# A change to a kernel

A Trainium2 kernel in raw Bass. Each change is traced through the code before it is run; then its result is given, and at the end why.

## The inputs

From the reference program:

~~~python
D_MODEL = 1024
BATCH = 1
SEQ = 512
DEPTH = 1
CHUNK = 64
Q_BLOCK = 128
EPS = 1e-6
GLA_HEADS = 4
GLA_DK = D_MODEL // 2 // GLA_HEADS
GLA_DV = D_MODEL // GLA_HEADS
GLA_GATE_RANK = 16
GLA_GATE_TEMP = 16.0
DSA_HEADS = 8
DSA_HEAD_DIM = 128
IDX_HEADS = 8
IDX_DIM = 64
TOPK_MAX = 256
N_GROUPS = 4
EXPERTS_PER_GROUP = 8
N_EXPERTS = N_GROUPS * EXPERTS_PER_GROUP
TOP_K_EXPERTS = 2
EXPERT_HIDDEN = D_MODEL // 2
GLA_QK_W = GLA_HEADS * GLA_DK
GLA_V_W = GLA_HEADS * GLA_DV
DSA_W = DSA_HEADS * DSA_HEAD_DIM
IN_SPLITS = (GLA_QK_W, GLA_QK_W, GLA_V_W, GLA_GATE_RANK, GLA_V_W,
             DSA_W, DSA_W, DSA_W, IDX_HEADS * IDX_DIM, IDX_DIM, IDX_HEADS,
             D_MODEL, D_MODEL)
IN_WIDTH = sum(IN_SPLITS)
kernel_name = "hybrid_gla_dsa_hiermoe_block"
_drawn_inputs = setup_inputs
def setup_inputs(seed: int = 0) -> dict:
    key = jax.random.key(seed)
    ks = jax.random.split(key, 24)
    f32 = jnp.float32
    L, D, F = DEPTH, D_MODEL, EXPERT_HIDDEN
    def nrm(k, shape, scale):
        return jax.random.normal(k, shape, f32) * scale
    return {
        "x": nrm(ks[0], (BATCH, SEQ, D), 1.0),
        "norm1_g": 1.0 + nrm(ks[1], (L, D), 0.05),
        "w_in": nrm(ks[2], (L, D, IN_WIDTH), D ** -0.5),
        "gla_w_a2": nrm(ks[3], (L, GLA_GATE_RANK, GLA_QK_W), GLA_GATE_RANK ** -0.5),
        "gla_b_a": nrm(ks[4], (L, GLA_QK_W), 0.02),
        "gla_norm_g": 1.0 + nrm(ks[5], (L, GLA_DV), 0.05),
        "dsa_q_norm_g": 1.0 + nrm(ks[6], (L, DSA_HEAD_DIM), 0.05),
        "dsa_k_norm_g": 1.0 + nrm(ks[7], (L, DSA_HEAD_DIM), 0.05),
        "idx_k_ln_g": 1.0 + nrm(ks[8], (L, IDX_DIM), 0.05),
        "idx_k_ln_b": nrm(ks[9], (L, IDX_DIM), 0.02),
        "w_branch_gla": nrm(ks[10], (L, GLA_V_W, D), GLA_V_W ** -0.5),
        "w_branch_dsa": nrm(ks[11], (L, DSA_W, D), DSA_W ** -0.5),
        "w_out": nrm(ks[12], (L, D, D), D ** -0.5),
        "norm2_g": 1.0 + nrm(ks[13], (L, D), 0.05),
        "w_router_group": nrm(ks[14], (L, D, N_GROUPS), D ** -0.5),
        "b_router_group": nrm(ks[15], (L, N_GROUPS), 0.01),
        "w_router_expert": nrm(ks[16], (L, D, N_EXPERTS), D ** -0.5),
        "b_router_expert": nrm(ks[17], (L, N_EXPERTS), 0.01),
        "w_exp_gate": nrm(ks[18], (L, N_EXPERTS, D, F), D ** -0.5),
        "w_exp_up": nrm(ks[19], (L, N_EXPERTS, D, F), D ** -0.5),
        "w_exp_down": nrm(ks[20], (L, N_EXPERTS, F, D), F ** -0.5),
    }
def setup_inputs(seed=0):
    import zlib
    import numpy as np
    out = dict(_drawn_inputs(seed))
    spreads = {}
    factors = {'gla_b_a': 5.175,
     'dsa_q_norm_g': 3.841,
     'dsa_k_norm_g': 3.947,
     'idx_k_ln_b': 3.817,
     'b_router_group': 31.508,
     'b_router_expert': 5.509}
    for name, (base, spread) in spreads.items():
        noise = np.random.default_rng([zlib.crc32(name.encode()), seed]).standard_normal(out[name].shape)
        drawn = base * np.exp(spread * noise) if base else spread * noise
        out[name] = __import__('jax').numpy.asarray(drawn.astype(out[name].dtype))
    for name, factor in factors.items():
        out[name] = (out[name] * factor).astype(out[name].dtype)
    return out
~~~

## The kernel

This version passes the check below. Parts that the changes do not touch are left out, as marked.

~~~python
from contextlib import ExitStack
import numpy as np
import concourse.bass as bass
from concourse import mybir
ALU = mybir.AluOpType
ACT = mybir.ActivationFunctionType
F32 = mybir.dt.float32
F32R = mybir.dt.float32r
BF16 = mybir.dt.bfloat16
I32 = mybir.dt.int32
U32 = mybir.dt.uint32
AX = mybir.AxisListType.X
P = 128
CHUNK = 64
# ... lines 15 to 19 left out
WIDE = 64
NEG = -1.0e30
TAKEN = -3.0e38
PIECE = 4096
class Steps:
# ... lines 25 to 30 left out
    def settle(self, n=None):
        self.eng.wait_ge(self.sem, self.base + (self.n if n is None else n))
def encoder_block(nc, x, norm1_g, w_in, gla_w_a2, gla_b_a, gla_norm_g, dsa_q_norm_g, dsa_k_norm_g,
# ... lines 34 to 36 left out
    _, S, D = x.shape
# ... lines 38 to 43 left out
    ID = idx_k_ln_g.shape[1]
    G = w_router_group.shape[2]
    NE = w_router_expert.shape[2]
    EPG = NE // G
    F = w_exp_gate.shape[3]
    IH = (w_in.shape[2] - (2 * GH * DK + 2 * D + RANK + 3 * D + ID + 2 * D)) // (ID + 1)
    TOPK = min(TOPK_MAX, S // 4)
    T = S // P
    K = D // P
    NCH = S // CHUNK
    BLK = 512
    HALF = F // 2
# ... lines 56 to 63 left out
    PAIRS_E = NE // 2
    MAX_TILES = (S - 1) // SLOTS + 1
    xd = x[0].rearrange("(t p) d -> p t d", p=P)
    outd = out[0].rearrange("(t p) d -> p t d", p=P)
# ... lines 68 to 71 left out
    x2_rows = nc.dram_tensor("x2_rows", (S, D), F32).ap()
# ... lines 73 to 76 left out
    wdd = w_exp_down[0].rearrange("e (h p c) d -> e p h c d", h=2, c=2)
    with ExitStack() as ctx:
# ... lines 79 to 100 left out
        bank = [ctx.enter_context(nc.psum_tensor(f"bank{i}", [P, 512], F32)) for i in range(8)]
        def piece(i, n=1, words=None, off=0):
            return arena[:, i * PIECE + off:i * PIECE + off + (words or n * PIECE - off)]
        def piece_r(i, words=PIECE, off=0):
# ... lines 105 to 128 left out
        x2 = piece(10).rearrange("p (t d) -> p t d", t=T)
# ... lines 130 to 160 left out
        R = len(ring)
# ... lines 162 to 164 left out
        def wdn_half(e, h):
            return second_halves[e] if h == 1 and e < 2 else wdn[e % 3][:, h]
        def both_of(e):
            i, j = ring[2 * e % R], ring[(2 * e + 1) % R]
            a, b = min(i, j), max(i, j)
            both = arena[:, a * PIECE:(b + 1) * PIECE].rearrange("p (q w) -> p q w", w=PIECE)[:, ::(b - a), :]
            return both.rearrange("p q (k f) -> p q k f", k=K), int(i > j)
        def product_bank(e):
            return bank[{1: 6, NE - 1: 4}.get(e, 0)]
        def y_bank(e):
            return bank[{1: 3, NE - 1: 7}.get(e, 1)]
        def gate_half(e):
            return product_bank(e)[:, both_of(e)[1] * HALF:(both_of(e)[1] + 1) * HALF]
        def up_half(e):
            return product_bank(e)[:, (1 - both_of(e)[1]) * HALF:(2 - both_of(e)[1]) * HALF]
# ... lines 180 to 182 left out
        y_hi = [[piece_r(i, 512, at + 512 * hf) for hf in range(2)] for i, at in y_places]
        y_lo = [[piece_r(i, 512, at + 1024 + 512 * hf) for hf in range(2)] for i, at in y_places]
        pick = [piece_r(11, 512, at) for at in (3584, 1024)]
        m_pick = [piece_r(0, 512, 512 * hf) for hf in range(2)]
        m_scratch = piece(0, words=D, off=1024)
        rsg = m2(1024, 2 * TOP_E * T * NE).rearrange("p (k t v e) -> p k t v e", k=TOP_E, t=T, v=2)
        ident = sb("ident", [P, P])
        before = sb("before", [P, P], BF16)
# ... lines 191 to 193 left out
        eps = sb("eps", [P, 1])
        no_token = sb("no_token", [P, MORE, 2], I32)
        bias = [bias0, sb("bias1", [P, 2 * P]), bias2, sb("bias3", [P, 4 * P])]
        in_slot = bias[3][:, :].rearrange("p (t k r) -> p t k r", t=T, k=TOP_E)
# ... lines 198 to 204 stand in the diff
        lngb = sb("lngb", [ID, 2])
        wi = sb("wi", [P, T, IH])
        ms = sb("ms", [P, T])
        rs = sb("rs", [P, T])
# ... lines 209 to 224 left out
        slot_no = sb("slot_no", [P, WIDE])
# ... lines 226 to 246 left out
        idx_pair = sb("idx_pair", [P, PAIRS_E], I32)
        tok_pair = sb("tok_pair", [P, 2, PAIRS_E])
        row_more = sb("row_more", [P, 2], I32)
        tok_more = sb("tok_more", [P, 2])
        names = """setup_done g1_loaded wsm_loaded small_loaded ms_ready xn_ready xT_ready hT_hi_ready hT_lo_ready
# ... lines 252 to 254 left out
            qk_rms_ready qk_ready bias_ready a_ready a_abs a_exp la_ready suf_ready kd_ready kdec_ready
            ind_ready decay_ready kv_ready state_ready o_ready o_normed oT_ready AT_ready logit_ready
            lmax_ready prob_ready probn_ready pT_ready pT_evicted av_done BT_ready AT_used f_free f_ready mix_ready
            x_again low_mix_used x_out_ready x2_ready h2_ms x2_stored x2T_ps x2T_ready lg_ps lg_taken exps_in exps_out
# ... lines 259 to 265 stand in the diff
        wout_lo_ready = [sem(f"wout_lo_ready{i}") for i in range(2)]
        acc_free = [sem(f"acc_free{i}") for i in range(2)]
        x_loaded = [sem(f"x_loaded{i}") for i in range(T)]
        w_loaded = [sem(f"w_loaded{i}") for i in range(8)]
        wgu_loaded = [sem(f"wgu_loaded{i}") for i in range(R)]
        wdn_loaded = [sem(f"wdn_loaded{i}") for i in range(3)]
# ... lines 272 to 274 left out
        N_IQ, N_GQ, N_GK, N_GV, N_GR, N_Q, N_DV, N_SA, N_END = [
# ... lines 276 to 278 left out
        def pair_places(pair):
            b, second = divmod(pair, 2)
            if b in (B_GK, B_GV + 1, B_GR + 1):
                return 2 * 3 + second, 2 * 4 + second
            if b == B_DV:
                return 2 * 10 + 1 - second, 2 * 8 + 1 - second
            if pair == 2 * B_SA:
                return 2 * 5 + 1, 2 * 8
            return 2 * 1 + second, 2 * 2 + second
        def quarter(kind, q):
            at = pair_places(q // 2)[kind == w_hi]
            i, off = at // 2, at % 2 * PAIR
            return (piece(i, words=PAIR, off=off) if kind == w_raw else piece_r(i, PAIR, off)).rearrange(
# ... lines 292 to 305 left out
        split_behind = list(loads_behind)
# ... lines 307 to 309 left out
        ADMITTED = slice(P, S)
        def split_through(n):
            upto = n
            while upto < min(n + 4, Q_END - 1) and split_behind[upto + 1] <= n:
                upto += 1
            return upto
        SETUP_EPS, SETUP_WSM, SETUP_IDENT, SETUP_ALL, SETUP_TOKENS = 1, 2, 3, 4, 5
# ... lines 317 to 326 stand in the diff
        def wdn_loads(e):
            return 16 * (e // 3 + 3)
        def combined_in(e):
# ... lines 330 to 339 stand in the diff
        UNITS = H * T
        SMALL_DMAS = 9
        def first_rows_T(k):
            return bank[2 + k % 6][:, k // 6 * P:(k // 6 + 1) * P]
# ... lines 344 to 352 left out
        def _(sp):
# ... lines 354 to 359 left out
            with nc.allow_non_contiguous_dma(reason="a few narrow columns, once"):
# ... lines 361 to 363 left out
            with nc.allow_non_contiguous_dma(reason="a few narrow columns, once"):
# ... lines 365 to 402 left out
            for hf in range(2):
                sp.dma_start(wout_sb[hf], woutd[:, :, hf * BLK:(hf + 1) * BLK]).then_inc(s["wout_loaded"], 16)
# ... lines 405 to 409 left out
            def load_down(e):
                sp.dma_start(wdn[e % 3], wdd[e]).then_inc(wdn_loaded[e % 3], 16)
            def load_down_half(e, h, c=slice(0, 2)):
                sp.dma_start(wdn_half(e, h)[:, c, :], wdd[e][:, h, c, :]).then_inc(wdn_loaded[e % 3], 16)
# ... lines 414 to 421 left out
            sp.dma_start(x2, xd).then_inc(s["x_again"], 16)
            CHUNKS = slice(0, K), slice(0, K // 2), slice(K // 2, K)
            def load(u, ks=CHUNKS[0]):
# ... lines 425 to 428 left out
                sp.dma_start(w_place[u % R][:, ks, :], src[u // 2][:, ks, :]).then_inc(wgu_loaded[u % R], 16)
            def load_both(e, ks, u):
                sp.dma_start(w_place[2 * e % R][:, ks, :], wgd[e][:, ks, :]).then_inc(wgu_loaded[u % R], 16)
                sp.dma_start(w_place[(2 * e + 1) % R][:, ks, :], wud[e][:, ks, :]).then_inc(wgu_loaded[u % R], 16)
# ... lines 433 to 459 left out
            sp.wait_ge(s["gu_ready"], 1)
# ... lines 461 to 463 left out
            load(R + 2, CHUNKS[1])
            load(R + 3, CHUNKS[1])
            sp.wait_ge(s["gu_ready"], 2)
            load(R + 2, CHUNKS[2])
            load(R + 3, CHUNKS[2])
            for e in range(4, NE - 1):
                if e > 4:
                    sp.wait_ge(s["gu_ready"], e - 2)
# ... lines 472 to 478 left out
                if e == 4:
                    sp.wait_ge(s["y_ready"], 1)
                    load_down_half(3, 0)
                if e < NE - 2:
                    sp.wait_ge(s["y_ready"], e - 2)
                    if e == 4:
                        load_down_half(4, 0)
                    else:
                        load_down(e)
# ... lines 488 to 496 stand in the diff
                sp.wait_ge(s["y_ready"], NE)
                with sp.Fori(0, n_more) as t:
                    e = sp.value_load(own_i[0:1, bass.ds(t, 1)], min_val=0, max_val=NE - 1)
                    sp.wait_ge(s["y_ready"], t + NE)
                    sp.dma_start(w_place[0], expert(wgd, e)).then_inc(s["m_w"], 16)
# ... lines 502 to 510 stand in the diff
        @block.tensor
        def _(pe):
            mm, tr = nc.tensor.matmul, nc.tensor.transpose
# ... lines 514 to 516 left out
            def feature_pass(n, i):
# ... lines 518 to 523 left out
                cols = ADMITTED if n < N_GQ else slice(0, S)
                for k in range(K):
                    last = mm(bank[n % 2][:, cols], w[:, k, :], h[:, k, cols],
# ... lines 527 to 532 left out
            def token_tile(n):
                begin(n)
                b, t = divmod(n, 4)
# ... lines 536 to 602 left out
            def index_logits(u):
                i, h = u // IH + 1, u % IH
                n, half = (i + 1) * P, slice(h % 2 * ID, h % 2 * ID + ID)
# ... lines 606 to 620 left out
            for n in range(N_GV, N_GR):
# ... lines 622 to 628 left out
                elif t < T:
# ... lines 630 to 635 left out
                    mm(bank[3][:, :], suffix[:, :], g_log, start=True, stop=True).then_inc(s["suf_ready"], 1)
# ... lines 637 to 644 left out
            def mean_square(j):
# ... lines 646 to 649 left out
                mm(bank[2][:, :], mean_m[:, :], sq_lo[j % 2], start=False, stop=True).then_inc(s["qk_ms_ready"], 1)
            def pair_kv(t, two):
# ... lines 652 to 658 left out
                for h in (2 * two, 2 * two + 1):
                    for c in range(2):
                        rows = slice(c * CHUNK, (c + 1) * CHUNK)
# ... lines 662 to 665 left out
            def pair_out(t):
# ... lines 667 to 669 left out
                for h in range(GH):
                    for c in range(2):
                        rows = slice(c * CHUNK, (c + 1) * CHUNK)
# ... lines 673 to 810 left out
            PASSES = (HIGH, LOW_MIX, LOW_W), (LOW_MIX, LOW_W, HIGH)
            def out_pass(n, i, ks):
                hf, t = divmod(n, T)
                m, w = ((mix_hi, wout_hi[hf]), (mix_lo, wout_hi[hf]), (mix_hi, wout_lo[hf]))[i]
                first, last_one = i == PASSES[hf][0], i == PASSES[hf][-1]
# ... lines 816 to 853 left out
            def first_rows(t, ks=range(K)):
# ... lines 855 to 858 left out
                if t == 0:
                    pe.wait_ge(s["x2_ready"], 2 * T if K - 1 in ks else T + 1)
# ... lines 861 to 876 left out
            for j in range(T):
                last = mm(bank[3][:, 0:NE], ones_b[:, :], mask_b[:, j, :],
# ... lines 879 to 884 left out
            def slot_scales():
                pe.wait_ge(s["rsg_ready"], 1)
                for t in range(T):
                    for k in range(TOP_E):
                        for half in range(2):
                            last = mm(bank[2][half * WIDE:(half + 1) * WIDE, 0:2 * NE], in_slot[:, t, k, :],
# ... lines 891 to 893 left out
            def gather_transposes(b, done, ks=range(K)):
                for k in ks:
                    last = tr(bank[4 + k // 4 * 3][:, k % 4 * P:(k % 4 + 1) * P],
# ... lines 897 to 918 stand in the diff
                                  halves[k // 2][:, k % 2, hf * 512:(hf + 1) * 512], start=(k == 0), stop=(k == F // P - 1))
                last.then_inc(done, 1)
            def combine_tile(onto, picked, hi, lo, t, done):
                mm(onto, picked[:, t * P:(t + 1) * P], hi, start=True, stop=False)
                mm(onto, picked[:, t * P:(t + 1) * P], lo, start=False, stop=True).then_inc(done, 1)
            def combine(tiles):
                for c in tiles:
                    p, j = divmod(c, TILES)
                    hf, t = divmod(j, T)
                    if t == 0:
                        pe.wait_ge(s["pick_ready"], 2 * p + hf + 1)
                        pe.wait_ge(s["y_lo_ready"], 4 * p + 4 if hf else 4 * p + 3)
# ... lines 931 to 963 stand in the diff
                gather_transposes(p % 2, s["xg_T"], ks)
            def transposes_of(e):
                pe.wait_ge(s["hid_ready"], e + 1)
                hidden_transposes(s["hidT_ps"])
            def down_of(e):
                pe.wait_ge(s["hidT_ready"], e + 1)
# ... lines 970 to 976 stand in the diff
            for e in range(2):
# ... lines 978 to 1000 stand in the diff
                    pe.wait_ge(s["m_w"], t * 48 + 48)
                    pe.wait_ge(s["he_ready"], t + (NE + 1))
                    gate_up(bank[0], both_of(0)[0], 0, s["gu_ready"])
                    pe.wait_ge(s["hid_ready"], t + (NE + 1))
                    hidden_transposes(s["hidT_ps"])
                    pe.wait_ge(s["hidT_ready"], t + (NE + 1))
                    down(bank[1], [wdn[0][:, h] for h in range(2)], 0, s["y_ready"])
                    pe.wait_ge(s["y_lo_ready"], t * 2 + (2 * NE + 2))
                    pe.wait_ge(s["m_pick"], t * 2 + 2)
                    for j in range(TILES):
                        hf, i = divmod(j, T)
                        if j >= 3:
# ... lines 1013 to 1019 stand in the diff
            act.wait_ge(s["setup_done"], SETUP_EPS)
            A(orr[:, 0:1], eps[:, 0:1], ACT.Sqrt)
            def square_rows(i, t):
# ... lines 1023 to 1025 left out
            def root_rows(i, t):
                act.wait_ge(s["ms_ready"], i + 1)
                A(ms[:, t:t + 1], ms[:, t:t + 1], ACT.Sqrt, bias=eps[:, 0:1]).then_inc(s["rs_ready"], 1)
            for i, t in enumerate((*LATER, 0)):
                square_rows(i, t)
                root_rows(i, t)
            done = [1]
            def split_hi(upto):
                while done[0] <= min(upto, Q_END - 1):
                    q = done[0]
# ... lines 1036 to 1038 left out
                    A(quarter(w_hi, q), quarter(w_raw, q), ACT.Copy).then_inc(s["whi_ready"], 1)
                    done[0] += 1
# ... lines 1041 to 1050 left out
            A(wsm_hi, wsm, ACT.Copy).then_inc(s["wsm_hi_ready"], 1)
# ... lines 1052 to 1059 left out
            for c in range(4):
# ... lines 1061 to 1063 left out
                A(qiT[:, c, ADMITTED], bank[n % 2][:, ADMITTED], ACT.Copy).then_inc(acc_free[n % 2], 1)
# ... lines 1065 to 1067 left out
                if c == 3:
                    act.wait_ge(s["ki_norm_step"], KI_VAR)
                    A(ki_raw[0:ID, :], bank[6][0:ID, :], ACT.Sqrt, bias=eps[0:ID, 0:1]).then_inc(s["ki_std_ready"], 1)
            def evict_tokens(n, first, dst, func=ACT.Copy):
                half, t = divmod(n - first, T)
                act.wait_ge(s["acc_ready"], n + 1)
                A(dst[:, t, half * BLK:(half + 1) * BLK], bank[n % 2][:, :], func).then_inc(acc_free[n % 2], 1)
# ... lines 1075 to 1088 left out
            def gate_log(t):
                act.wait_ge(s["a_abs"], t + 1)
                A(g_log, g_abs, ACT.Exp).then_inc(s["act_s"], 1)
                act.wait_ge(s["act_s"], t + 1)
                A(g_abs, g_log, ACT.Ln, bias=one[:, 0:1]).then_inc(s["a_exp"], 1)
# ... lines 1094 to 1110 left out
            def root(j):
# ... lines 1112 to 1114 left out
                A(rms[j % 2], bank[2][:, :], ACT.Sqrt, bias=eps[:, 0:1]).then_inc(s["qk_rms_ready"], 1)
            def evict_out(t, hf):
                act.wait_ge(s["oT_ready"], 2 * t + hf + 1)
                A(AT[:, 4 * hf:4 * hf + 4, t * P:(t + 1) * P],
                  bank[7][:, :].rearrange("p (k t) -> p k t", k=4), ACT.Copy).then_inc(s["AT_ready"], 1)
            for j in range(2 * H):
# ... lines 1121 to 1127 left out
                A(sq_hi[j % 2], sq[j % 2], ACT.Copy).then_inc(s["qk_sq_ready"], 1)
# ... lines 1129 to 1133 left out
                if r == 2:
# ... lines 1135 to 1138 left out
                    last.then_inc(s["act_s"], 1)
                    act.wait_ge(s["act_s"], T + t + 1)
                    A(ors[:, t, :], oms[:, t, :], ACT.Sqrt, bias=eps[:, 0:1]).then_inc(s["ors_ready"], 1)
# ... lines 1142 to 1155 left out
            def hi_of(dst, src, k, done_):
                A(dst[:, k], src[:, k], ACT.Copy).then_inc(s[done_], 1)
# ... lines 1158 to 1163 left out
            def evict_probT(u):
# ... lines 1165 to 1168 left out
                A(probT[u % 2][:, 0:n], bank[4 + u % 2][:, 0:n], ACT.Copy).then_inc(s["pT_evicted"], 1)
            def evict_head(h):
                act.wait_ge(s["av_done"], T * (h + 1))
                A(BT[:, h, :], bank[6 + h % 2][:, :], ACT.Copy).then_inc(s["BT_ready"], 1)
# ... lines 1173 to 1203 left out
            rows = x2_rows.rearrange("(t p) d -> p t d", p=P)
# ... lines 1205 to 1210 left out
            def root_of_x2(t):
                act.wait_ge(s["h2_ms"], T + t + 2)
                A(ms[:, t:t + 1], ms[:, t:t + 1], ACT.Sqrt, bias=ms_first[:, t:t + 1]).then_inc(s["h2_rs"], 1)
            def evict_x2T(t, hf):
                act.wait_ge(s["x2T_ps"], T * hf + t + 1)
                A(x2T[:, 4 * hf:4 * hf + 4, t * P:(t + 1) * P],
                  bank[hf][:, :].rearrange("p (k t) -> p k t", k=4), ACT.Copy).then_inc(s["x2T_ready"], 1)
# ... lines 1218 to 1220 left out
            A(ms_first[:, :], ms_first[:, :], ACT.Identity, bias=eps[:, 0:1]).then_inc(s["h2_ms"], 1)
            act.dma_start(rows[:, :, 0:BLK], x2[:, :, 0:BLK]).then_inc(s["x2_stored"], 16)
            for t in range(T):
                evict_x2T(t, 0)
            for t in range(T):
                act.wait_ge(s["x2_ready"], T + t + 1)
                evict_x2T(t, 1)
                act.dma_start(rows[:, t, BLK:D], x2[:, t, BLK:D]).then_inc(s["x2_stored"], 16)
# ... lines 1229 to 1233 left out
            def high_parts(onto, b, q, done):
                for hf in range(2):
                    half = (hf + q) % 2
                    rows = slice(half * WIDE, (half + 1) * WIDE)
                    A(y_hi[b][hf][rows, :], onto[rows, :], ACT.Copy).then_inc(done, 1)
            act.wait_ge(s["slot_sc_ready"], 1)
# ... lines 1240 to 1258 stand in the diff
                with act.Fori(0, n_more) as t:
                    act.wait_ge(s["m_xg"], t * 16 + 16)
                    A(m_scratch[0:WIDE, :], xg[0][0:WIDE, :], ACT.Square, scale=float(D) ** -0.5,
                      accum_out=m_ms[0:WIDE, :]).then_inc(s["m_sq"], 1)
                    act.wait_ge(s["m_sq"], t + 1)
                    A(m_ms[0:WIDE, :], m_ms[0:WIDE, :], ACT.Sqrt, bias=eps[0:WIDE, 0:1]).then_inc(s["m_root"], 1)
                    act.wait_ge(s["gu_ready"], t + (NE + 1))
                    act.wait_ge(s["m_rs"], t * 3 + 3)
                    A(silu_g, gate_half(0), ACT.Silu, scale=m_sc[:, 0:1]).then_inc(s["silu_ready"], 1)
                    act.wait_ge(s["hidT_ps"], t + (NE + 1))
                    A(hidT, bank[5][:, 0:HALF].rearrange("p (c h s) -> p c h s", c=2, h=2), ACT.Copy)\
# ... lines 1270 to 1283 stand in the diff
            st = Steps(dve, s["dve_s"])
            st.did(V.memset(gate_in[0:GATE_LO, :].bitcast(F32), 1.0))
            st.did(V.memset(gate_in[GATE_LO:GATE_HI_AGAIN, :].bitcast(F32), 0.0))
            st.did(V.memset(gate_in[GATE_HI_AGAIN:GATE_ROWS, :].bitcast(F32), 1.0))
# ... lines 1288 to 1292 left out
            def lo_of_rows(n, k, cols, picture):
                dve.wait_ge(s["hT_hi_ready"], n + k + 1)
                V.scalar_tensor_tensor(hT_lo[:, k, cols], picture, g1c[:, k:k + 1],
                                       hT_hi[:, k, cols].bitcast(F32), ALU.mult, ALU.subtract)\
                    .then_inc(s["hT_lo_ready"], 1)
            for i, t in enumerate(LATER):
# ... lines 1299 to 1304 left out
            V.tensor_tensor(wsm_lo, wsm, wsm_hi.bitcast(F32), ALU.subtract).then_inc(s["wsm_lo_ready"], 1)
            for k in range(K):
                lo_of_rows(K, k, slice(0, P), first_rows_T(k))
# ... lines 1308 to 1335 left out
            for i in range(1, T):
                n = (i + 1) * P
                for h in range(IH):
# ... lines 1339 to 1342 left out
                    else:
                        dve.wait_ge(s["relu_used"], u)
                        V.scalar_tensor_tensor(bias[i][:, :], relu[u % 2][:, 0:n], wi[:, i, h:h + 1],
                                               bias[i][:, :], ALU.mult, ALU.add).then_inc(s["relu_used"], 1)
# ... lines 1347 to 1371 left out
            for t in range(T):
                dve.wait_ge(s["a_exp"], t + 1)
                st.settle()
                V.tensor_tensor(g_log, g_min, g_abs, ALU.subtract).then_inc(s["la_ready"], 1)
# ... lines 1376 to 1411 left out
            for n in range(N_GR, N_Q):
                half, t = divmod(n - N_GR, T)
# ... lines 1414 to 1477 left out
            V.engine_nop().then_inc(s["f_free"], 1)
# ... lines 1479 to 1494 left out
            for k in range(K):
                dve.wait_ge(s["wout_hi_ready"], k + 1)
                V.tensor_tensor(wout_lo[0][:, k, :], wout_sb[0][:, k, :], wout_hi[0][:, k, :].bitcast(F32),
                                ALU.subtract).then_inc(wout_lo_ready[0], 1)
            dve.wait_ge(s["x_again"], 16)
            def add(n):
                hf, t = divmod(n, T)
                dve.wait_ge(s["x_out_ready"], n + 1)
                V.tensor_tensor(x2[:, t, hf * BLK:(hf + 1) * BLK], bank[4 + n % 4][:, :],
                                x2[:, t, hf * BLK:(hf + 1) * BLK], ALU.add).then_inc(s["x2_ready"], 1)
# ... lines 1505 to 1559 left out
            def evict_gathered(q, done, g2=g2w):
# ... lines 1561 to 1565 left out
                last.then_inc(done, 1)
# ... lines 1567 to 1583 left out
            V.engine_nop().then_inc(s["exps_in"], 1)
# ... lines 1585 to 1656 left out
            def add_tile(j, picture):
                hf, t = divmod(j, T)
                return V.tensor_tensor(x2[:, t, hf * BLK:(hf + 1) * BLK], picture,
                                       x2[:, t, hf * BLK:(hf + 1) * BLK], ALU.add)
            def add_combined(tiles):
                for c in tiles:
                    dve.wait_ge(s["comb_ps"], c + 1)
                    if c >= TILES:
                        dve.wait_ge(s["x_added"], c - TILES + 1)
                    add_tile(c % TILES, bank[COMB_BANKS[c % 3]][:, :]).then_inc(s["x_added"], 1)
            def pick_tokens(p):
# ... lines 1668 to 1673 stand in the diff
                V.tensor_tensor(y_lo[b][hf][rows, :], onto[rows, :], y_hi[b][hf][rows, :].bitcast(F32), ALU.subtract)\
                    .then_inc(done, 1)
            def gated(e):
                dve.wait_ge(s["silu_ready"], e + 1)
                if e in (1, NE - 1):
                    dve.wait_ge(s["hidT_ps"], e)
                V.scalar_tensor_tensor(hid, up_half(e), slot_sc[:, 1, e:e + 1], silu_g,
                                       ALU.mult, ALU.mult).then_inc(s["hid_ready"], 1)
            def low_parts(e):
                for hf in range(2):
                    dve.wait_ge(s["y_hi_ready"], 2 * e + hf + 1)
                    low_part(y_bank(e), e // 2 % 2, e % 2, hf, s["y_lo_ready"])
            gated(0)
            gated(1)
            low_parts(0)
            dve.wait_ge(s["xg_T"], 2)
            for q in range(2):
                evict_gathered(q, s["he_ready"])
            low_parts(1)
            pick_tokens(0)
            for e in range(2, NE - 2):
                p, q = divmod(e, 2)
                gated(e)
                if p + 1 < PAIRS_E:
                    dve.wait_ge(s["xg_T"], p + 2)
                    evict_gathered(q, s["he_ready"])
                first, second, third = combined_in(e)
                add_combined(first + second + third)
# ... lines 1702 to 1720 stand in the diff
                    V.tensor_copy(tok_more[0:WIDE, 0:1], row_more[0:WIDE, 0:1])
                    V.tensor_copy(tok_more[WIDE:P, 1:2], row_more[WIDE:P, 0:1]).then_inc(s["m_rs"], 1)
                    dve.wait_ge(s["m_root"], t + 1)
                    V.reciprocal(m_sc[0:WIDE, 0:1], m_ms[0:WIDE, :])
                    V.reciprocal(m_sc[WIDE:P, 0:1], m_ms[0:WIDE, :]).then_inc(s["m_rs"], 1)
# ... lines 1726 to 1728 left out
                    for hf in range(2):
                        V.tensor_scalar(m_pick[hf], tok_iota, tok_more[:, hf:hf + 1], None, ALU.is_equal)\
                            .then_inc(s["m_pick"], 1)
# ... lines 1732 to 1735 left out
                    for hf in range(2):
                        dve.wait_ge(s["y_hi_ready"], t * 2 + (2 * NE + hf + 1))
                        low_part(bank[1], 0, 0, hf, s["y_lo_ready"])
                    for j in range(TILES):
# ... lines 1740 to 1749 stand in the diff
            st = Steps(pool, s["pool_s"])
            def step(instruction):
                st.did(instruction)
                st.settle()
# ... lines 1754 to 1761 left out
            ones_where(ident[:, :], 1.0, (0, 1, [[-1, P]]), (0, -1, [[1, P]]))
            pool.engine_nop().then_inc(s["setup_done"], 1)
# ... lines 1764 to 1779 left out
            def split_lo(first, end):
                for q in range(first, end):
                    pool.wait_ge(s["whi_ready"], q + 1)
                    Q.tensor_tensor(quarter(w_lo, q), quarter(w_raw, q), quarter(w_hi, q).bitcast(F32),
                                    ALU.subtract).then_inc(s["wlo_ready"], 1)
# ... lines 1785 to 1801 left out
            pool.engine_nop().then_inc(s["setup_done"], 1)
# ... lines 1803 to 1858 left out
            for k in range(K):
                pool.wait_ge(s["wout_hi_ready"], K + k + 1)
                Q.tensor_tensor(wout_lo[1][:, k, :], wout_sb[1][:, k, :], wout_hi[1][:, k, :].bitcast(F32),
                                ALU.subtract).then_inc(wout_lo_ready[1], 1)
            pool.wait_ge(s["table_zero"], 16)
            def scatter(entries, k, t, end, done):
                pool.indirect_dma_start(
                    out=row_token, out_offset=bass.IndirectOffsetOnAxis(ap=entries[:, k, t:t + 1], axis=0),
                    in_=entry[:, k, t, :], in_offset=None, bounds_check=end - 1, oob_is_err=False)\
                    .then_inc(done, 16)
# ... lines 1869 to 1880 left out
            def gather(sl, tokens, done):
                pool.indirect_dma_start(
                    out=xg[sl], out_offset=None, in_=x2_rows,
                    in_offset=bass.IndirectOffsetOnAxis(ap=tokens, axis=0),
                    bounds_check=S - 1, oob_is_err=False).then_inc(done, 16)
# ... lines 1886 to 1894 left out
            with pool.If(n_more > 0):
                pool.wait_ge(s["xg_T"], PAIRS_E)
# ... lines 1897 to 1901 left out
                for t in range(MORE):
                    with pool.If(n_more > t):
                        if t >= 1:
                            pool.wait_ge(s["xg_T"], PAIRS_E + t)
                            pool.wait_ge(s["m_sq"], t)
                            pool.wait_ge(s["m_rs"], 3 * t)
                        for half in range(2):
                            pool.dma_start(row_more[half * WIDE:half * WIDE + SLOTS, :],
                                           row_token[t * SLOTS:(t + 1) * SLOTS, :]).then_inc(s["m_idx"], 16)
                        pool.wait_ge(s["m_idx"], 32 * (t + 1))
# ... lines 1912 to 1930 left out
~~~

## The check

Each version is built for the chip and then run in the instruction-level simulator with its race detector on. The run must end, and the outputs must be finite and agree with the reference within bounds. A version can fail by a data race, a semaphore race, a deadlock, NaN or inf, wrong values, a read of memory that it has not written, or a refusal by the build. The simulator fills memory that was never written with NaN and refuses most reads of bytes that still belong to an earlier tile.

## Change 1, to the kernel above

~~~diff
--- before.py
+++ after.py
@@ -198,7 +198,10 @@
         tok_of = m2(2560, T * TOP_E * NE).rearrange("p (t k q e) -> p t k q e", t=T, k=TOP_E, q=2)
         silu_g = bias[1][:, :]
         hid = bias[3][:, 0:256]
-        hidT = bias[3][:, 256:512].rearrange("p (c h s) -> p c h s", c=2, h=2)
+        hidT, hidT_last = [columns.rearrange("p (c h s) -> p c h s", c=2, h=2)
+                           for columns in (bias[3][:, 256:512], piece(5, words=256))]
+        def hidT_of(e):
+            return hidT_last if e == NE - 1 else hidT
         tok_iota = sb("tok_iota", [P, S])[:, :]
         g1c = sb("g1c", [P, K])
         gqk = sb("gqk", [P, 2])
@@ -259,7 +262,7 @@
             maskb_ready rank_ready counts_ready placed idx_ps idx_ready rsg_ready sel_ready last_sel_ready slot_sc_ps slot_sc_ready scattered_more table_zero
             small_w_ready own_ready xg_T he_ready gu_ready silu_ready hid_ready hidT_ps hidT_ready
             gu_part y_ready y_hi_ready y_lo_ready pick_ready comb_ps x_added
-            m_w m_idx m_xg m_pick m_comb m_added
+            m_w m_idx m_xg m_pick m_comb m_added more_added
             wr_loaded rs_ready
             ki_std_ready ors_ready h2_rs gla_loaded m_sq m_root m_rs out_stored dve_s act_s pool_s""".split()
         s = {n: sem(n) for n in names}
@@ -317,10 +320,18 @@
         KI_MEAN, KI_CEN, KI_SQ, KI_VAR = 1, 2, 3, 4
         TILES = 2 * T
         COMB_BANKS = (2, 3, 6)
-        COPIED = {3: 0, TILES - 1: 4}
+        COPIED = {1: 0, 3: 2, 5: 3}
+        LAST_BANKS = 6, 0, 1, 2, 4, 3, 5, 7
         ADDED = [j for j in range(TILES) if j not in COPIED]
         def last_added(j):
             return TILES * (PAIRS_E - 1) + ADDED.index(j) + 1
+        def last_copied(j):
+            return 2 * T + list(COPIED).index(j) + 1
+        ALL_ADDED, ALL_COPIED = last_added(ADDED[-1]), 2 * T + len(COPIED)
+        y_last = y_hi[(PAIRS_E - 1) % 2], y_lo[(PAIRS_E - 1) % 2]
+        def rows_of(e, hf):
+            half = (hf + e) % 2
+            return slice(half * WIDE, (half + 1) * WIDE), slice((1 - half) * WIDE, (2 - half) * WIDE)
         LOTS = {R: 4, R + 1: 4, R + 2: 2, R + 3: 2, 2 * NE - 4: 2, 2 * NE - 3: 2, 2 * NE - 2: 2, 2 * NE - 1: 2}
         def wgu_loads(u):
             return 16 * sum(LOTS.get(v, 1) for v in range(u % R, u + 1, R))
@@ -330,10 +341,7 @@
             p, q = divmod(e, 2)
             if p == 0:
                 return [], [], []
-            tiles = list(range(TILES * (p - 1), TILES * p))
-            if p == PAIRS_E - 1:
-                return ([], tiles[6:], []) if q else (tiles[:3], tiles[3:4], tiles[4:6])
-            tiles = tiles[T * q:T * q + T]
+            tiles = list(range(TILES * (p - 1), TILES * p))[T * q:T * q + T]
             first = 2 if q else 0
             return tiles[:first], tiles[first:first + 1], tiles[first + 1:]
         assert NE % 3 == 2 and NE % 2 == 0
@@ -488,9 +496,11 @@
             sp.wait_ge(s["gu_ready"], NE - 3)
             load_both(NE - 1, CHUNKS[1], 2 * NE - 2)
             load_both(NE - 1, CHUNKS[2], 2 * NE - 1)
-            for e in (NE - 2, NE - 1):
-                sp.wait_ge(s["y_ready"], e - 2)
-                load_down(e)
+            sp.wait_ge(s["y_ready"], NE - 4)
+            load_down(NE - 2)
+            sp.wait_ge(s["y_ready"], NE - 3)
+            for h in range(2):
+                load_down_half(NE - 1, h)
             sp.wait_ge(s["own_ready"], 1)
             n_more = sp.value_load(own_i[0:1, MORE:MORE + 1], min_val=0, max_val=MORE)
             with sp.If(n_more > 0):
@@ -502,9 +512,13 @@
                     sp.dma_start(w_place[1], expert(wud, e)).then_inc(s["m_w"], 16)
                     sp.dma_start(wdn[0], expert_down(e))\
                         .then_inc(s["m_w"], 16)
-            for j in ADDED:
+                sp.wait_ge(s["more_added"], 1)
+            for j in (1, 0, 3, 2, 5, 4, 6, 7):
                 hf, t = divmod(j, T)
-                sp.wait_ge(s["x_added"], last_added(j))
+                if j in COPIED:
+                    sp.wait_ge(s["act_s"], last_copied(j))
+                else:
+                    sp.wait_ge(s["x_added"], last_added(j))
                 sp.dma_start(outd[:, t, hf * BLK:(hf + 1) * BLK], x2[:, t, hf * BLK:(hf + 1) * BLK])\
                     .then_inc(s["out_stored"], 16)
             sp.wait_ge(s["out_stored"], 16 * TILES)
@@ -897,22 +911,23 @@
                               xg[b].rearrange("p (q k) -> p k q", k=K)[:, k, :], ident[:, :])
                 if K - 1 in ks:
                     last.then_inc(done, 1)
-            def gate_up(onto, both, q, done, parts=(), second_lot=None):
-                for k in range(K):
+            def gate_up(onto, both, q, done, parts=(), ks=range(K)):
+                for k in ks:
                     if k in parts:
                         last.then_inc(s["gu_part"], 1)
-                    if k == K // 2 and second_lot is not None:
-                        pe.wait_ge(*second_lot)
                     for hf in range(2):
                         last = mm(onto[hf * WIDE:(hf + 1) * WIDE, :], hTe[q][:, k, :],
                                   both[:, :, k, hf * HALF:(hf + 1) * HALF], start=(k == 0), stop=(k == K - 1))
-                last.then_inc(done, 1)
+                if K - 1 in ks:
+                    last.then_inc(done, 1)
             def hidden_transposes(done):
                 for c in range(2):
                     last = tr(bank[5][:, c * P:(c + 1) * P], hid.rearrange("p (q c) -> p c q", c=2)[:, c, :], ident[:, :])
                 last.then_inc(done, 1)
-            def down(onto, halves, q, done):
+            def down(onto, halves, q, done, hidT=hidT, second_lot=None):
                 for k in range(F // P):
+                    if k == F // P // 2 and second_lot is not None:
+                        pe.wait_ge(*second_lot)
                     for hf in range(2):
                         half = (hf + q) % 2
                         last = mm(onto[half * WIDE:(half + 1) * WIDE, :], hidT[:, k % 2, k // 2, :],
@@ -931,33 +946,47 @@
                     if c >= 3:
                         pe.wait_ge(s["x_added"], c - 2)
                     combine_tile(bank[COMB_BANKS[c % 3]][:, :], pick[hf], y_hi[p % 2][hf], y_lo[p % 2][hf], t, s["comb_ps"])
+            def keep(j):
+                hf, t = divmod(j, T)
+                mm(bank[LAST_BANKS[j]][:, :], ident[:, :], x2[:, t, hf * BLK:(hf + 1) * BLK], start=True, stop=False)
+            def last_part(j, q):
+                hf, t = divmod(j, T)
+                return mm(bank[LAST_BANKS[j]][:, :], pick[q][:, t * P:(t + 1) * P], y_last[q][hf],
+                          start=(q == 0 and j not in COPIED), stop=(q == 1))
             def combine_last():
-                p = PAIRS_E - 1
-                pe.wait_ge(s["x_added"], TILES * p)
-                for j, b in COPIED.items():
-                    hf, t = divmod(j, T)
-                    mm(bank[b][:, :], ident[:, :], x2[:, t, hf * BLK:(hf + 1) * BLK], start=True, stop=False)
-                for j in range(TILES):
-                    hf, t = divmod(j, T)
-                    if t == 0:
-                        pe.wait_ge(s["pick_ready"], 2 * p + hf + 1)
-                        pe.wait_ge(s["y_lo_ready"], 4 * p + 4 if hf else 4 * p + 3)
-                    b = COPIED[j] if j in COPIED else COMB_BANKS[ADDED.index(j) % 3]
-                    if j not in COPIED and ADDED.index(j) >= 3:
-                        pe.wait_ge(s["x_added"], last_added(ADDED[ADDED.index(j) - 3]))
-                    cols = slice(t * P, (t + 1) * P)
-                    mm(bank[b][:, :], pick[hf][:, cols], y_hi[p % 2][hf], start=j not in COPIED, stop=False)
-                    mm(bank[b][:, :], pick[hf][:, cols], y_lo[p % 2][hf], start=False, stop=True)\
-                        .then_inc(s["comb_ps"], 1)
+                both = 2 * (NE - 2)
+                pe.wait_ge(s["pick_ready"], 2 * PAIRS_E)
+                pe.wait_ge(s["y_lo_ready"], both + 1)
+                for j in range(2):
+                    last_part(j, 0)
+                pe.wait_ge(s["y_lo_ready"], both + 2)
+                for j in range(2, T):
+                    last_part(j, 0)
+                keep(5)
+                last_part(4, 0)
+                pe.wait_ge(s["y_lo_ready"], both + 3)
+                for j in range(T):
+                    last_part(j, 1).then_inc(s["comb_ps"], 1)
+                for j in (5, 6):
+                    last_part(j, 0)
+                pe.wait_ge(s["y_lo_ready"], both + 4)
+                for j in (4, 5, 6):
+                    last_part(j, 1).then_inc(s["comb_ps"], 1)
+                last_part(7, 0)
+                last_part(7, 1).then_inc(s["comb_ps"], 1)
             def product(e):
                 gate, up = 2 * e, 2 * e + 1
-                up_loaded = wgu_loaded[up % R], wgu_loads(up)
                 pe.wait_ge(wgu_loaded[gate % R], wgu_loads(gate))
-                if e < NE - 2:
-                    pe.wait_ge(*up_loaded)
+                pe.wait_ge(wgu_loaded[up % R], wgu_loads(up))
                 pe.wait_ge(s["he_ready"], e + 1)
-                gate_up(product_bank(e), both_of(e)[0], e % 2, s["gu_ready"], {0: (2, 4, 6), 1: (4,)}.get(e, ()),
-                        up_loaded if e >= NE - 2 else None)
+                gate_up(product_bank(e), both_of(e)[0], e % 2, s["gu_ready"], {0: (2, 4, 6), 1: (4,)}.get(e, ()))
+            def product_front(e):
+                pe.wait_ge(wgu_loaded[2 * e % R], wgu_loads(2 * e))
+                pe.wait_ge(s["he_ready"], e + 1)
+                gate_up(product_bank(e), both_of(e)[0], e % 2, s["gu_ready"], ks=range(K // 2))
+            def product_back(e):
+                pe.wait_ge(wgu_loaded[(2 * e + 1) % R], wgu_loads(2 * e + 1))
+                gate_up(product_bank(e), both_of(e)[0], e % 2, s["gu_ready"], ks=range(K // 2, K))
             def next_rows(p, ks=range(K)):
                 pe.wait_ge(s["he_ready"], 2 * p)
                 pe.wait_ge(xg_loaded[p % 2], 16 * ((p + 1) // 2))
@@ -970,7 +999,8 @@
                 pe.wait_ge(wdn_loaded[e % 3], wdn_loads(e))
                 if e >= 1 and y_bank(e) is bank[1]:
                     pe.wait_ge(s["y_lo_ready"], 2 * e)
-                down(y_bank(e), [wdn_half(e, h) for h in range(2)], e % 2, s["y_ready"])
+                down(y_bank(e), [wdn_half(e, h) for h in range(2)], e % 2, s["y_ready"], hidT_of(e),
+                     (wdn_loaded[e % 3], wdn_loads(e) + 16) if e == NE - 1 else None)
             product(0)
             slot_scales()
             product(1)
@@ -978,23 +1008,37 @@
                 transposes_of(e)
                 next_rows(1, range(e * K // 2, (e + 1) * K // 2))
                 down_of(e)
-            for e in range(2, NE):
+            for e in range(2, NE - 2):
                 first, second, third = combined_in(e)
-                if e < NE - 1:
-                    product(e)
-                if e % 2 == 0 and e < NE - 2:
+                product(e)
+                if e % 2 == 0:
                     next_rows(e // 2 + 1)
                 combine(first)
-                if e == NE - 2:
-                    product(NE - 1)
                 transposes_of(e)
                 combine(second)
                 down_of(e)
                 combine(third)
+            before_last = range(TILES * (PAIRS_E - 2), TILES * (PAIRS_E - 1))
+            product_front(NE - 2)
+            combine(before_last[0:3])
+            product_back(NE - 2)
+            combine(before_last[3:6])
+            transposes_of(NE - 2)
+            product_front(NE - 1)
+            combine(before_last[6:8])
+            product_back(NE - 1)
+            pe.wait_ge(s["x_added"], TILES * (PAIRS_E - 1))
+            keep(1)
+            pe.wait_ge(s["hidT_ready"], NE - 1)
+            transposes_of(NE - 1)
+            keep(3)
+            down_of(NE - 2)
+            down_of(NE - 1)
+            combine_last()
             n_more = pe.value_load(own_i[0:1, MORE:MORE + 1], min_val=0, max_val=MORE)
             with pe.If(n_more > 0):
-                pe.wait_ge(s["x_added"], TILES * (PAIRS_E - 1))
-                pe.wait_ge(s["y_lo_ready"], 2 * NE)
+                pe.wait_ge(s["x_added"], ALL_ADDED)
+                pe.wait_ge(s["act_s"], ALL_COPIED)
                 with pe.Fori(0, n_more) as t:
                     pe.wait_ge(s["m_xg"], t * 16 + 16)
                     gather_transposes(0, s["xg_T"])
@@ -1013,7 +1057,6 @@
                             pe.wait_ge(s["m_added"], t * TILES + (j - 2))
                         combine_tile(bank[COMB_BANKS[j % 3]][:, :], m_pick[hf], y_hi[0][hf], y_lo[0][hf], i, s["m_comb"])
                     pe.wait_ge(s["m_added"], t * TILES + TILES)
-            combine_last()
         @block.scalar
         def _(act):
             A = nc.scalar.activation
@@ -1240,19 +1283,34 @@
             def silu(e):
                 act.wait_ge(s["gu_ready"], e + 1)
                 A(silu_g, gate_half(e), ACT.Silu, scale=slot_sc[:, 0, e:e + 1]).then_inc(s["silu_ready"], 1)
-            for e in range(NE):
+            def evict_hidT(e):
+                act.wait_ge(s["hidT_ps"], e + 1)
+                A(hidT_of(e), bank[5][:, 0:HALF].rearrange("p (c h s) -> p c h s", c=2, h=2), ACT.Copy)\
+                    .then_inc(s["hidT_ready"], 1)
+            for e in range(NE - 2):
                 p, q = divmod(e, 2)
-                if e not in (1, NE - 1):
+                if e != 1:
                     silu(e)
-                act.wait_ge(s["hidT_ps"], e + 1)
-                A(hidT, bank[5][:, 0:HALF].rearrange("p (c h s) -> p c h s", c=2, h=2), ACT.Copy)\
-                    .then_inc(s["hidT_ready"], 1)
-                if e in (0, NE - 2):
+                evict_hidT(e)
+                if e == 0:
                     silu(e + 1)
                 act.wait_ge(s["y_ready"], e + 1)
                 if p >= 2:
                     act.wait_ge(s["comb_ps"], TILES * (p - 1))
                 high_parts(y_bank(e), p % 2, q, s["y_hi_ready"])
+            for e in (NE - 2, NE - 1):
+                silu(e)
+                evict_hidT(e)
+            act.wait_ge(s["comb_ps"], TILES * (PAIRS_E - 2))
+            for e in (NE - 2, NE - 1):
+                act.wait_ge(s["y_ready"], e + 1)
+                for hf in range(2):
+                    rows, _ = rows_of(e, hf)
+                    A(y_last[e % 2][hf][rows, :], y_bank(e)[rows, :], ACT.Copy).then_inc(s["y_hi_ready"], 1)
+            for j in COPIED:
+                hf, t = divmod(j, T)
+                act.wait_ge(s["comb_ps"], TILES * (PAIRS_E - 1) + j + 1)
+                A(x2[:, t, hf * BLK:(hf + 1) * BLK], bank[LAST_BANKS[j]][:, :], ACT.Copy).then_inc(s["act_s"], 1)
             n_more = act.value_load(own_i[0:1, MORE:MORE + 1], min_val=0, max_val=MORE)
             with act.If(n_more > 0):
                 act.wait_ge(s["comb_ps"], TILES * (PAIRS_E - 1))
@@ -1270,14 +1328,6 @@
                         .then_inc(s["hidT_ready"], 1)
                     act.wait_ge(s["y_ready"], t + (NE + 1))
                     high_parts(bank[1], 0, 0, s["y_hi_ready"])
-            for i, (j, b) in enumerate(COPIED.items()):
-                hf, t = divmod(j, T)
-                act.wait_ge(s["comb_ps"], TILES * (PAIRS_E - 1) + j + 1)
-                A(x2[:, t, hf * BLK:(hf + 1) * BLK], bank[b][:, :], ACT.Copy).then_inc(s["act_s"], 1)
-                act.wait_ge(s["act_s"], 2 * T + i + 1)
-                act.dma_start(outd[:, t, hf * BLK:(hf + 1) * BLK], x2[:, t, hf * BLK:(hf + 1) * BLK])\
-                    .then_inc(s["out_stored"], 16)
-            act.wait_ge(s["out_stored"], 16 * TILES)
         @block.vector
         def _(dve):
             V = nc.vector
@@ -1668,6 +1718,13 @@
                 for hf in range(2):
                     V.tensor_scalar(pick[hf], tok_iota, tok_pair[:, hf, p:p + 1], None, ALU.is_equal)\
                         .then_inc(s["pick_ready"], 1)
+            def pick_last():
+                for q in range(2):
+                    for hf in range(2):
+                        rows, _ = rows_of(q, hf)
+                        last = V.tensor_scalar(pick[q][rows, :], tok_iota[rows, :], tok_pair[rows, hf, PAIRS_E - 1:PAIRS_E],
+                                               None, ALU.is_equal)
+                    last.then_inc(s["pick_ready"], 1)
             def low_part(onto, b, q, hf, done):
                 half = (hf + q) % 2
                 rows = slice(half * WIDE, (half + 1) * WIDE)
@@ -1702,19 +1759,25 @@
                 if q == 1:
                     pick_tokens(p)
                 low_parts(e)
-            first, second, third = combined_in(NE - 2)
+            before_last = range(TILES * (PAIRS_E - 2), TILES * (PAIRS_E - 1))
+            add_combined(before_last[0:3])
             gated(NE - 2)
-            add_combined(first)
+            add_combined(before_last[3:8])
+            pick_last()
             gated(NE - 1)
-            add_combined(second + third)
-            low_parts(NE - 2)
-            first, second, third = combined_in(NE - 1)
-            add_combined(first + second + third)
-            pick_tokens(PAIRS_E - 1)
-            low_parts(NE - 1)
+            for e in (NE - 2, NE - 1):
+                for hf in range(2):
+                    rows, other = rows_of(e, hf)
+                    dve.wait_ge(s["y_hi_ready"], 2 * e + hf + 1)
+                    V.tensor_tensor(y_last[e % 2][hf][other, :], y_bank(e)[rows, :],
+                                    y_last[e % 2][hf][rows, :].bitcast(F32), ALU.subtract).then_inc(s["y_lo_ready"], 1)
+            for j in ADDED:
+                dve.wait_ge(s["comb_ps"], TILES * (PAIRS_E - 1) + j + 1)
+                add_tile(j, bank[LAST_BANKS[j]][:, :]).then_inc(s["x_added"], 1)
             n_more = dve.value_load(own_i[0:1, MORE:MORE + 1], min_val=0, max_val=MORE)
             with dve.If(n_more > 0):
-                dve.wait_ge(s["x_added"], TILES * (PAIRS_E - 1))
+                dve.wait_ge(s["x_added"], ALL_ADDED)
+                dve.wait_ge(s["act_s"], ALL_COPIED)
                 with dve.Fori(0, n_more) as t:
                     dve.wait_ge(s["xg_T"], t + (PAIRS_E + 1))
                     evict_gathered(0, s["he_ready"])
@@ -1740,10 +1803,7 @@
                         dve.wait_ge(s["m_comb"], t * TILES + (j + 1))
                         add_tile(j, bank[COMB_BANKS[j % 3]][:, :]).then_inc(s["m_added"], 1)
                     dve.wait_ge(s["m_added"], t * TILES + TILES)
-            for j in ADDED:
-                dve.wait_ge(s["comb_ps"], TILES * (PAIRS_E - 1) + j + 1)
-                dve.wait_ge(s["x_added"], TILES * (PAIRS_E - 1))
-                add_tile(j, bank[COMB_BANKS[ADDED.index(j) % 3]][:, :]).then_inc(s["x_added"], 1)
+                V.engine_nop().then_inc(s["more_added"], 1)
         @block.gpsimd
         def _(pool):
             Q = nc.gpsimd
~~~

### Trace

1. The hunks in order. T=4, TILES=8, NE=32, PAIRS_E=16.
 - `hidT_last` is added at `piece(5, words=256)`, selected for e=31.
 - Semaphore `more_added` is added.
 - `COPIED` becomes {1:0, 3:2, 5:3}, `LAST_BANKS` = 6,0,1,2,4,3,5,7; `last_copied`, `y_last` and `rows_of` are added.
 - `combined_in` loses its last-pair case.
 - SP loads the down weights of expert 31 as two halves, and stores all eight output tiles itself.
 - : `gate_up` takes `ks`; `down` takes `hidT` and `second_lot`; new `keep`, `last_part`, `product_front`, `product_back`; `combine_last` gets a new body; the tail is reordered.
 - ACT: the tail does silu and hidT for both experts, then high parts, then three copies; its output DMAs go.
 - DVE: `pick_last`, crossed low parts and final adds come before the `n_more` branch, which ends in `more_added`.

2. `hidT_last` in piece 5. What else lives there? The ring, wdn and `y_places` definitions are left out. ACT writes it after `hidT_ps` reaches 32, behind every PE read of weights up to expert 31's product. The down weights of 30 and 31, xg and y are the unknown neighbours. The printed lines show no conflict, so nothing is claimed. PE reads it only after `hidT_ready` reaches 32.

3. Sets of values in `y_last`. (PAIRS_E-1)%2 = 1, so `y_last[0]` is `y_hi[1]` and `y_last[1]` is `y_lo[1]`. For expert 30, hf=0: `rows_of` gives rows 0-63 high and 64-127 low. For hf=1 this swaps. Expert 31 is mirrored. `down` writes columns hf in half (hf+q)%2, the same rows ACT reads. One 128-row matmul then adds high plus low of one expert, provided the pick has that expert's tokens in both halves.

4. `pick_last`: `pick[q][rows]` compares `tok_pair[rows, hf]` with half (hf+q)%2. The old `pick[hf]` paired with `y_hi[b][hf]`, whose rows of that half belong to expert q. Both halves of `pick[q]` thus name expert 30+q. Values are right. `pick_ready` goes 30 to 32, and PE waits for 2*16=32. The overwrite follows the DVE wait for `comb_ps` 120, so the tiles of pair 14 have read the old pick.

5. Are `y_hi[1]` and `y_lo[1]` free? Pair 13 used them in tiles 104..111. ACT waits `comb_ps` >= 8*14=112 before its first high write, and DVE follows through `y_hi_ready` 61. Closed. The low subtraction reads PSUM and SBUF at one start partition and writes SBUF at another 64-row half, one PSUM input only; legal.

6. Progress of the tail. PE `product_front(30)`, tiles 112..114 (x_added 110..112), `product_back(30)`, tiles 115..117 need x_added 113..115. DVE adds 112..114 before `gated(30)`, giving 115. `gated(30)` needs gu_ready 31, already issued. Tiles 118 and 119 need 116 and 117, added after `gated(30)`. `transposes_of(31)` needs hid_ready 32; ACT reaches `silu(31)` after evicting hidT 30, whose transposes precede it. No cycle.

7. Single buffers. `silu(31)` overwrites `silu_g` after hidT_ps 31, which follows hid_ready 31. `gated(31)` waits hidT_ps 31 before rewriting `hid`. Bank 5 is rewritten after `pe.wait_ge(s["hidT_ready"], NE - 1)`. All three close.

8. Final banks. Bank 0 (`keep(1)`): x_added 120 comes after `gated(30)` on DVE, which implies the silu read. Banks 2, 3 and 6: their last tiles are covered by 120. Bank 1 (j=2): PE waits y_lo_ready 62. Bank 4 (j=4): hid_ready 32. Bank 5 (j=6): hidT_ready 32. Bank 7 (j=7): y_lo_ready 64. `start` is true once per bank, by `keep` or by q=0. `comb_ps` increments come in j order 0..7, giving 121..128, matching ACT and DVE.

9. Removed waits. DVE dropped its wait for x_added 120 before the last adds, but comb_ps 121 is posted by PE after PE waited for 120. ACT's DMA waits on act_s move to SP, which now waits for act_s 9, 10, 11 beside its own x_added waits, 121..125. In the extra loop, PE and DVE wait 125 and 11 before reusing banks 2, 3, 6 and x2. SP waits `more_added` before any store in that branch.

10. Weights for the split products. `load_both(31, CHUNKS[1], 62)` signals slot 62%R and the second chunk signals slot 63%R; the value of R is not printed. In any case 62%R and 63%R differ, so front and back wait on distinct semaphores, each for the full total of its lot.

11. Down weights of 31. SP issues, with nothing between:
 `for h in range(2): load_down_half(NE - 1, h)`, each `.then_inc(wdn_loaded[e % 3], 16)`, so both on `wdn_loaded[1]`. Before them the value is wdn_loads(28) = 16*(9+3) = 192. PE waits `wdn_loads(31)` = 16*13 = 208 for half 0, then `wdn_loads(e) + 16` = 224 for half 1. Can 208 be met by anything but the first DMA? The Trainium skill's DMA page says that each of up to 16 engines posts its own +1, that completion is not FIFO per issuing engine, and that two DMAs in flight sharing one semaphore let an intermediate wait pass early. For example, 10 increments of h=0 plus 6 of h=1 give 208 while part of half 0 is still arriving.

12. Does another wait order them? `sp.wait_ge(s["y_ready"], NE - 3)` stands before both, none between. PE's other waits (hidT_ready, y_lo_ready) say nothing about these DMAs. Before the change slot 1 had one load for expert 31, and 208 was its full total. The printed waits for `m_w` (t*48+48) and `m_idx` (32(t+1)) ask for the total; this wait does not. The 224 wait is sound; the 208 wait is not. k=0 and k=1 of `down` read half 0 after it.

13. Weighing. Values, banks, buffers and progress close where the lines are printed; piece 5's neighbours remain unseen. The fault found is the wait for 208, which increments from either of two unordered DMAs can satisfy. It exists on every schedule as an ambiguity, whether or not the data arrives late in a run. The forecast is a semaphore race on `wdn_loaded[1]`; a data race on the half's bytes is the other possible name for it.

Verdict before the run: it fails with a semaphore race (chance of passing: 22 in 100).

### Result

The version failed with a semaphore race.

~~~text
SemaphoreRace: PE (I-5542) waits for semaphore $250 wdn_loaded1 >= 208, which can be met by SP (I-440) (incremented it to 208) and also by SP (I-441) (incremented it to 224): on hardware the wait may pass after either.
~~~

## Trying a fix

Step 11 found this fault: I-440 is the first half load on `wdn_loaded[1]`, I-441 the second, and PE's 208 admits a mixture of both. The second load must follow the first one's completion; an SP wait supplies this without another semaphore and keeps the halves.

~~~diff
--- before.py
+++ after.py
@@ -500,6 +500,7 @@
             load_down(NE - 2)
             sp.wait_ge(s["y_ready"], NE - 3)
-            for h in range(2):
-                load_down_half(NE - 1, h)
+            load_down_half(NE - 1, 0)
+            sp.wait_ge(wdn_loaded[(NE - 1) % 3], wdn_loads(NE - 1))
+            load_down_half(NE - 1, 1)
             sp.wait_ge(s["own_ready"], 1)
             n_more = sp.value_load(own_i[0:1, MORE:MORE + 1], min_val=0, max_val=MORE)
~~~

SP now issues the second half only after 192 + 16 = 208, so its increments are ordered after all that PE's first wait counts, and 224 remains the full total. The new SP wait depends only on loads already issued, so it adds no cycle, and no semaphore is added. The remaining risk is a fault that the first one hid, chiefly `hidT_last` in `piece(5, words=256)`, whose neighbours are not printed. Chance of passing: 80 in 100.

The patched version passed the check.

The patched version passed, so the race is gone in the simulator; it was not run on a chip. The patch cures the fault with more order than needed: the two halves no longer load at once, and SP's later work waits too. Hence "The second load must follow the first one's completion" is too strong: a separate semaphore, waited for at 16, would also do. The start of `down` on half 0 is kept.

## Why change 1 failed

The deciding rule comes from the Trainium skill's DMA page: each participating engine posts its own +1, completion is not FIFO per issuing engine, and two DMAs in flight on one semaphore can let a wait for an intermediate value pass early.

On a chip, matmuls k=0 and k=1 could read weights of half 0 that have not arrived (not run). In the passing kernel, `load_down(e)` was one DMA for expert 31, so PE's wait asked for the full total.

The trace in hindsight. The forecast was right, and steps 11 and 12 decided it. Step 2 rested on left-out placements for piece 5, and step 10 on an R whose value is not printed, though 62%R and 63%R differ for any R above 1. The patched version passes with `hidT_last`, the split products and the reordered tail unchanged, which settles those doubts for the simulator only. Step 13's other name, a data race on the half's bytes, was not what the check reported.

To carry over. When one DMA load is split into two so that compute can start on the first part, check that no wait asks for an intermediate total of a semaphore both DMAs increment while both can be in flight; where one does, give each part its own semaphore or put an ordering wait between them.
